# A change to a kernel

A Trainium2 kernel in Tile. Each change is traced through the code before it is run; then its result is given, and at the end why.

## The inputs

From the reference program:

~~~python
D_MODEL = 1024
BATCH = 1
SEQ = 1024
DEPTH = 1
CHUNK = 64
EPS = 1e-6
GLA_HEADS = 4
GLA_DK = 128
GLA_DV = 128
GLA_LOWRANK = 16
GLA_TAU = 16.0
GLA_QK = GLA_HEADS * GLA_DK
GLA_V = GLA_HEADS * GLA_DV
SGU_GROUPS = 4
SGU_GROUP_DIM = 128
SGU_BLOCK = 128
SGU_W = SGU_GROUPS * SGU_GROUP_DIM
PEER_HEADS = 8
PEER_DKEY = 256
PEER_NKEYS = 128
PEER_TOPK = 16
PEER_EXPERTS = PEER_NKEYS * PEER_NKEYS
PEER_TOKEN_BLOCK = 128
IN_COLS = (GLA_QK, GLA_QK, GLA_V, GLA_V, GLA_LOWRANK, SGU_W, SGU_W, D_MODEL, D_MODEL)
IN_WIDTH = sum(IN_COLS)
kernel_name = "hybrid_gla_sgu_peer_block"
_drawn_inputs = setup_inputs
def setup_inputs(seed: int = 0) -> dict:
    key = jax.random.key(seed)
    ks = jax.random.split(key, 24)
    f32 = jnp.float32
    L, D = DEPTH, D_MODEL
    nrm = lambda k, shape, scale: jax.random.normal(k, shape, f32) * scale
    return {
        "x": jax.random.normal(ks[0], (BATCH, SEQ, D), f32),
        "norm1_g": 1.0 + nrm(ks[1], (L, D), 0.02),
        "w_in": nrm(ks[2], (L, D, IN_WIDTH), D ** -0.5),
        "w_gate_up": nrm(ks[3], (L, GLA_LOWRANK, GLA_QK), GLA_LOWRANK ** -0.5),
        "b_gate": 1.0 + nrm(ks[4], (L, GLA_QK), 0.1),
        "gla_norm_g": 1.0 + nrm(ks[5], (L, GLA_V), 0.02),
        "sgu_ln_g": 1.0 + nrm(ks[6], (L, SGU_W), 0.02),
        "sgu_ln_b": nrm(ks[7], (L, SGU_W), 0.02),
        "sgu_w": nrm(ks[8], (L, SGU_GROUPS, SGU_BLOCK, SGU_BLOCK), 0.5 * SGU_BLOCK ** -0.5),
        "sgu_b": 1.0 + nrm(ks[9], (L, SGU_GROUPS, SGU_BLOCK), 0.02),
        "w_branch_a": nrm(ks[10], (L, GLA_V, D), GLA_V ** -0.5),
        "w_branch_b": nrm(ks[11], (L, SGU_W, D), SGU_W ** -0.5),
        "w_out": nrm(ks[12], (L, D, D), D ** -0.5),
        "norm2_g": 1.0 + nrm(ks[13], (L, D), 0.02),
        "peer_wq": nrm(ks[14], (L, D, PEER_HEADS * PEER_DKEY), D ** -0.5),
        "peer_k1": nrm(ks[15], (L, PEER_NKEYS, PEER_DKEY // 2), (PEER_DKEY // 2) ** -0.5),
        "peer_k2": nrm(ks[16], (L, PEER_NKEYS, PEER_DKEY // 2), (PEER_DKEY // 2) ** -0.5),
        "peer_u": nrm(ks[17], (L, PEER_EXPERTS, D), D ** -0.5),
        "peer_v": nrm(ks[18], (L, PEER_EXPERTS, D), PEER_HEADS ** -0.5),
        "final_g": 1.0 + nrm(ks[19], (D,), 0.02),
    }
def setup_inputs(seed=0):
    import zlib
    import numpy as np
    out = dict(_drawn_inputs(seed))
    spreads = {}
    factors = {'gla_norm_g': 64.664,
     'sgu_ln_g': 140.776,
     'sgu_ln_b': 138.804,
     'sgu_b': 65.345,
     'final_g': 22.737,
     'norm2_g': 20.09}
    for name, (base, spread) in spreads.items():
        noise = np.random.default_rng([zlib.crc32(name.encode()), seed]).standard_normal(out[name].shape)
        drawn = base * np.exp(spread * noise) if base else spread * noise
        out[name] = __import__('jax').numpy.asarray(drawn.astype(out[name].dtype))
    for name, factor in factors.items():
        out[name] = (out[name] * factor).astype(out[name].dtype)
    return out
~~~

## The kernel

This version passes the check below. Parts that the changes do not touch are left out, as marked.

~~~python
from contextlib import ExitStack
import concourse.bass as bass
import concourse.tile as tile
from concourse import mybir
from concourse.masks import make_identity
from concourse._compat import with_exitstack
F32 = mybir.dt.float32
F32R = mybir.dt.float32r
BF16 = mybir.dt.bfloat16
I32 = mybir.dt.int32
U32 = mybir.dt.uint32
AF = mybir.ActivationFunctionType
ALU = mybir.AluOpType
AX = mybir.AxisListType
SYNC = mybir.DependencyInfo(mybir.DependencyClass.Sync, mybir.DependencyReason.DATA)
NOSYNC = mybir.DependencyInfo(mybir.DependencyClass.NoSync, mybir.DependencyReason.DATA)
PSUM = bass.MemoryType.PSUM
DRAM = bass.MemoryType.DRAM
P = 128
T = 1024
D = 1024
DC = D // P
NBLK = T // P
EPS = 1e-6
HEADS = 8
TOPK = 16
HK = HEADS * TOPK
NEG = -3.0e38
GROUPS = ("gg", "ggd", "ddd")
HEAD = 72
GI = 4
GT = 32
G2 = 4
GVB = 6
RAWB = {"h": 3, "u": 2, "v": 2}
GUB = 5
GUX = 4
WZB = 2
ARB = 2
UAHEAD = (4, 2)
VAHEAD = 2
ROWV = (1, 3)
WRB = 2
TGB = 5
GAHEAD = 2
RATE_TOPK = 0.55
RATE_TOPK2 = 1.4
RATE_U = (0.35, 0.7, 0.65)
RATE_V = (0.2, 0.4, 0.3)
RATE_R = (0.25, 0.65)
RATE_G = 1.0
SCRATCH = 4096
RECTS = ((0, 1, 16), (1, 3, 8), (4, 4, 4), (8, 8, 1))
NCAND = sum(na * nb for _, na, nb in RECTS)
CH_SV, CH_K, CH_V, CH_R, CH_SU, CH_Q, CH_GA, CH_GB = 0, 4, 8, 12, 16, 20, 24, 32
@with_exitstack
def block_kernel(ctx: ExitStack, tc: tile.TileContext, a, out):
    nc = tc.nc
    kinds = "".join(GROUPS)
    DB = [b for b in range(NBLK) if kinds[b] == "d"]
    GB = [b for b in range(NBLK) if kinds[b] == "g"]
    ROWS = [GB[n] for n in ROWV]
    NB = len(DB)
    TB = NB * P
    const = ctx.enter_context(tc.tile_pool(name="const", bufs=1))
    keep = ctx.enter_context(tc.tile_pool(name="keep", bufs=1))
    dram = ctx.enter_context(tc.tile_pool(name="dram", bufs=1, space=DRAM))
    pmm = ctx.enter_context(tc.tile_pool(name="pmm", bufs=4, space=PSUM))
    gat = ctx.enter_context(tc.tile_pool(name="gat", bufs=1))
    fx0 = ctx.enter_context(ExitStack())
    pools = {"sm": fx0.enter_context(tc.tile_pool(name="psm", bufs=4, space=PSUM))}
    fr = fx0.enter_context(tc.tile_pool(name="fr", bufs=1))
    tkx = ctx.enter_context(ExitStack())
    kd = tkx.enter_context(tc.tile_pool(name="kd", bufs=1, side="right"))
    pools["gux"] = tkx.enter_context(tc.tile_pool(name="gux", bufs=1, side="right"))
    tk = tkx.enter_context(tc.tile_pool(name="tk", bufs=1, side="right"))
    ident = const.tile([P, P], F32, name="ident")
    make_identity(nc, ident)
    iota_f = const.tile([P, TOPK], BF16, name="iota_f")
    nc.gpsimd.iota(iota_f, pattern=[[1, TOPK]], base=0, channel_multiplier=0,
                   allow_small_or_imprecise_dtypes=True)
    h_d = [dram.tile([P, D], F32, name=f"h_d{b}") for b in range(NBLK)]
    n2_d = [dram.tile([P, D], F32, name=f"n2_d{b}") for b in range(NBLK)]
    s_d = [dram.tile([P, 2 * HEADS, P], F32, name=f"s_d{b}") for b in range(NBLK)]
    idx_f, ij, gate = {}, {}, {}
    for b in range(NBLK):
        if b in DB:
            ij[b] = kd.tile([P, 2, HK], F32, name=f"ij{b}")
        else:
            idx_f[b] = keep.tile([P, HK], F32, name=f"idx_f{b}")
        gate[b] = (kd if b in DB else keep).tile([P, HK], F32, name=f"gate{b}")
    g_d = {b: dram.tile([P // GT, P, P, GT], F32, name=f"g_d{b}") for b in DB}
    iota_r = const.tile([P, P], BF16, name="iota_r")
    nc.gpsimd.iota(iota_r, pattern=[[1, P]], base=0, channel_multiplier=0, allow_small_or_imprecise_dtypes=True)
    state0 = fr.tile([P, 4, P], F32, name="state", tag="state", bufs=2)
    nc.vector.memset(state0, 0.0)
    S = {"state": state0, "group": 0}
    last = {}
    def paced(ins):
        if "pe" in last:
            tc.add_manual_dep(ins.ins, last["pe"].name, SYNC, reason="pace")
        return ins.ins
    def queued(ins, engine):
        if engine in last:
            tc.add_manual_dep(ins.ins, last[engine].name, NOSYNC, reason="pace")
    def mm_ps(name):
        t = pmm.tile([P, 512], F32, name=name, tag="mm")
        return t
    def sm_ps(name):
        t = pools["sm"].tile([P, 512], F32, name=name, tag="sm")
        return t
    def rstd_of(pool, v, n, name):
        r = pool.tile([P, n], F32, name=name + "r", tag="nr", bufs=4)
        nc.vector.tensor_scalar(r.bitcast(I32), v.bitcast(I32), -0.5, float(0x5f3759df), op0=ALU.mult, op1=ALU.add)
        h = pool.tile([P, n], F32, name=name + "h", tag="nh", bufs=2)
        nc.vector.tensor_scalar(h, v, -0.5, None, op0=ALU.mult)
        q = pool.tile([P, n], F32, name=name + "q", tag="nq", bufs=2)
# ... lines 118 to 125 left out
    def var_tile(pool, n, name):
        return pool.tile([P, n], F32, name=name + "v", tag="nv", bufs=2)
    def square_half(pool, ss, x, half, junk):
        nc.scalar.activation(junk, x[:, half * 512:(half + 1) * 512], AF.Square, scale=D ** -0.5,
                             accum_out=ss[:, half:half + 1])
    def ss_tile(pool, name):
        return pool.tile([P, 2], F32, name=name + "ss", tag=name + "ss", bufs=4)
    def rstd_rows(pool, ss, name):
        v = var_tile(pool, 1, name)
        nc.vector.tensor_scalar(v, ss[:, 0:1], ss[:, 1:2], EPS, op0=ALU.add, op1=ALU.add)
        return rstd_of(pool, v, 1, name)
    def scale_rows(o, x, r, g):
        for half in range(2):
            hs = slice(half * 512, (half + 1) * 512)
            nc.vector.scalar_tensor_tensor(o[:, hs], x[:, hs], r, g[:, hs], op0=ALU.mult, op1=ALU.mult)
    def transpose_split(src, hi, lo, nch):
        for c0 in range(0, nch, 4):
            ps = sm_ps("tp")
            for c in range(4):
                nc.tensor.transpose(ps[:, c * P:(c + 1) * P], src[:, (c0 + c) * P:(c0 + c + 1) * P], ident)
            pv = ps.rearrange("p (c t) -> p c t", c=4)
            nc.scalar.activation(hi[:, c0:c0 + 4, :], pv, AF.Copy)
            nc.vector.tensor_tensor(lo[:, c0:c0 + 4, :], pv, hi[:, c0:c0 + 4, :].bitcast(F32), op=ALU.subtract)
    kT = const.tile([P, 2, P], F32, name="kT")
    wgb = fr.tile([17, 512], F32, name="wgb")
    wga = wgb
    mask = fr.tile([P, P], F32, name="mask")
# ... lines 153 to 156 left out
    ind = fr.tile([P, 2], F32, name="ind")
# ... lines 158 to 160 left out
    def bcast_row(pool, src, n, name, tag=None, bufs=1):
        t = pool.tile([P, n], F32, name=name, tag=tag or name, bufs=bufs)
        nc.sync.dma_start(t, src.to_broadcast([P, n]))
        return t
    wal = fr.tile([P, DC, 16], F32, name="wal")
    wsp = fr.tile([P, 4, P], F32, name="wsp")
    lnT = fr.tile([P, 2, 4], F32, name="lnT")
    sgb = fr.tile([P, 512], F32, name="sgb")
    gout = fr.tile([P, 512], F32, name="gout")
    def load_constants():
# ... lines 171 to 177 left out
        ones = fr.tile([P, P], F32, name="ones")
# ... lines 179 to 187 left out
    def front_all(groups, pump, after_group):
        TGM = max(len(g) for g in groups) * P
        fx = ExitStack()
        fp = fx.enter_context(tc.tile_pool(name="fp", bufs=1))
        wp = fx.enter_context(tc.tile_pool(name="wp", bufs=2))
        wk = fx.enter_context(tc.tile_pool(name="wk", bufs=2))
        def load_w(src, c0, n):
            hi = wp.tile([P, DC, n * P], F32R, name="whi", tag="whi")
            lo = wp.tile([P, DC, n * P], F32R, name="wlo", tag="wlo")
            for j in range(n):
                raw = wp.tile([P, DC, P], F32, name="wraw", tag="wraw", bufs=WRB)
                nc.sync.dma_start(raw, src[c0 + j])
                sl = slice(j * P, (j + 1) * P)
                nc.scalar.activation(hi[:, :, sl], raw, AF.Copy)
                eng = nc.gpsimd if S["group"] else nc.vector
                eng.tensor_tensor(lo[:, :, sl], raw, hi[:, :, sl].bitcast(F32), op=ALU.subtract)
            return hi, lo
        def mm3(ps, lh, ll, rh, rl, n, stop=True):
            for c in range(n):
                nc.tensor.matmul(ps, lh(c), rh(c), start=c == 0, stop=False)
                nc.tensor.matmul(ps, lh(c), rl(c), start=False, stop=False)
                mm = nc.tensor.matmul(ps, ll(c), rh(c), start=False, stop=stop and c == n - 1)
            last["pe"] = mm.ins
            pump(n * 3 * ps.shape[-1] / 2400.0)
        def pair(name, tag, n, TG):
            hi = fp.tile([P, n, TGM], F32R, name=name + "h", tag=tag + "h")
            lo = fp.tile([P, n, TGM], F32R, name=name + "l", tag=tag + "l")
            return hi[:, :, :TG], lo[:, :, :TG]
# ... lines 216 to 230 left out
        def proj_tr(G, src, c0, n, evac, m):
            mh, ml = m
            TG = G["TG"]
            for c2 in range(0, n, 2):
                hi, lo = load_w(src, c0 + c2, 2)
                for j in range(2):
                    sl = slice(j * P, (j + 1) * P)
                    ps = mm_ps("pt")
                    mm3(ps[:, :TG], lambda c: hi[:, c, sl], lambda c: lo[:, c, sl],
                        lambda c: mh[:, c, :], lambda c: ml[:, c, :], DC)
                    evac(c2 + j, ps[:, :TG])
        def per_block(G, name, tag):
            pairs = [fp.tile([P, 2, 512], F32, name=name, tag=f"{tag}{b}") for b in range(0, G["nb"], 2)]
            return [pairs[b // 2][:, b % 2, :] for b in range(G["nb"])]
        def sq():
            t = wk.tile([P, 512], BF16, name="sq", tag="sq", bufs=1)
            return t
        def norm1_load(G):
            G["kv"] = []
            xq = fp.tile([P, 1, D], F32, name="xq", tag="q")
            for b in range(G["nb"]):
                x = xq[:, b, :] if b < 1 else fp.tile([P, D], F32, name="xs", tag=f"s{2 * b - 2}")
                t0 = (G["g0"] + b) * P
                nc.sync.dma_start(x, a["x"][t0:t0 + P, :])
                G["kv"].append(x)
                if b == 0:
                    G["g1"] = bcast_row(fp, a["g1"], D, "g1", "grow")
        def norm1_rows(G, b):
            x = G["kv"][b]
            ss = ss_tile(wk, "r1")
            for half in range(2):
                square_half(wk, ss, x, half, sq())
            scale_rows(x, x, rstd_rows(wk, ss, "r1"), G["g1"])
        def norm1_tr(G):
            G["n1"] = pair("n1", "nA", DC, G["TG"])
            for b in range(G["nb"]):
                bl = slice(b * P, (b + 1) * P)
                transpose_split(G["kv"][b], G["n1"][0][:, :, bl], G["n1"][1][:, :, bl], DC)
        def sv_proj(G):
            G["sv"] = per_block(G, "sv", "s")
            proj_nat(G, a["wt"], CH_SV, lambda b, sl, ps: nc.scalar.activation(
                G["sv"][b][:, sl], ps, AF.Gelu_apprx_tanh), G["n1"])
        def sgu_block(G, b):
            sv, su, (ybh, ybl) = G["sv"][b], G["su"], G["yb"]
            st = wk.tile([P, 6], F32, name="st", tag="st")
            nc.vector.bn_stats(st, sv)
            mv = wk.tile([P, 2], F32, name="mv", tag="mv")
# ... lines 278 to 295 left out
        def decay_block(G, b):
            bl = slice(b * P, (b + 1) * P)
            zp = sm_ps("zp")
            nc.tensor.matmul(zp, G["alr"][:, bl], wga, start=True, stop=True)
            la = G["scr"][:, b, :]
            z = G["scr"][:, G["nb"] + b, :]
            nc.scalar.activation(z, zp, AF.Copy)
            nc.vector.scalar_tensor_tensor(la, z, -1.0, z, op0=ALU.mult, op1=ALU.min)
            return z, la
        def decay_ln(zl, la):
            nc.scalar.activation(la, la, AF.Exp)
            nc.scalar.activation(la, la, AF.Ln, bias=1.0)
            for z, l in zl:
                nc.vector.scalar_tensor_tensor(l, z, 0.0, l, op0=ALU.min, op1=ALU.subtract)
        def decay_rest(G, b, la):
            sp = sm_ps("sp")
            nc.tensor.matmul(sp, mask, la, start=True, stop=True)
            nc.scalar.activation(G["kd"][b], sp, AF.Exp, scale=1.0 / 16.0)
            tp = sm_ps("tot")
            for h in range(4):
                nc.tensor.matmul(tp[:, h * 2:h * 2 + 2], la[:, h * P:(h + 1) * P], ind, start=True, stop=True)
            dec = fp.tile([P, 8], F32, name="dec", tag=f"dec{b}")
            nc.scalar.activation(dec, tp[:, 0:8], AF.Exp, scale=1.0 / 16.0)
            G["dec"].append(dec)
        def state_block(G, b):
            kd, vv, dec = G["kd"][b], G["vv"][b], G["dec"][b]
            op = sm_ps("op")
            for ch in range(2):
# ... lines 324 to 328 left out
                new = fr.tile([P, 4, P], F32, name="state", tag="state", bufs=2)
# ... lines 330 to 338 left out
            ss = wk.tile([P, 4], F32, name="oss", tag="oss")
# ... lines 340 to 349 left out
        def branches(G):
            TG, nb, n1 = G["TG"], G["nb"], G["n1"]
            su = fp.tile([P, 4, TGM], F32, name="su", tag="q")
# ... lines 353 to 355 left out
            alr = fp.tile([17, TGM], F32, name="alr")
            nc.vector.memset(alr, 1.0)
            wah = wp.tile([P, DC, P], F32R, name="wah", tag="whi")
            wall = wp.tile([P, DC, P], F32R, name="wall", tag="wlo")
# ... lines 360 to 368 left out
            kvt = fp.tile([P, nb, D], F32, name="kv", tag="nBh")
            kv = [kvt[:, b, :] for b in range(nb)]
            G["scr"] = fp.tile([P, 2 * nb, 512], F32, name="scr", tag="nBl")
# ... lines 372 to 383 left out
            qT = fp.tile([P, 4, TGM], F32, name="qT", tag="q")
# ... lines 385 to 390 left out
            def r_evac(b, sl, ps):
                th = G["scr"][:, b, sl]
                nc.scalar.activation(th, ps, AF.Tanh, scale=0.5)
                rs = G["rs"][b][:, sl]
                nc.vector.scalar_tensor_tensor(rs, th, 1.0, ps, op0=ALU.add, op1=ALU.mult)
                nc.vector.tensor_tensor(rs, rs, gout[:, sl], op=ALU.mult)
# ... lines 397 to 402 left out
        def merge(G, nxt):
# ... lines 404 to 408 left out
            for c2 in range(0, DC, 2):
                tgs = {}
                for br, base in ((0, CH_GA), (1, CH_GB)):
                    def g_evac(j, ps):
                        tg = wk.tile([P, TGM], F32, name="tg", tag="tg", bufs=TGB)
                        nc.scalar.activation(tg[:, :TG], ps, AF.Tanh, scale=0.5)
                        tgs[br, j] = tg[:, :TG]
# ... lines 416 to 435 left out
            ht = [fp.tile([P, D], F32, name="ht", tag=("yah", "yal", "ybh", "ybl")[b]) for b in range(nb)]
# ... lines 437 to 442 left out
            def n2_tr(b):
                bl = slice(b * P, (b + 1) * P)
                transpose_split(ht[b], G["n2"][0][:, :, bl], G["n2"][1][:, :, bl], DC)
            for q2 in range(2):
                def o_evac(b, sl, ps):
                    hs = ht[b][:, q2 * 512 + sl.start:q2 * 512 + sl.stop]
                    nc.vector.scalar_tensor_tensor(hs, ps, 0.5, hs, op0=ALU.mult, op1=ALU.add)
                    if sl.start:
                        square_half(wk, ss[b], ht[b], q2, sq())
                    if q2 and sl.start:
                        nc.sync.dma_start(h_d[G["g0"] + b], ht[b])
                        scale_rows(ht[b], ht[b], rstd_rows(wk, ss[b], "r2"), g2)
                        nc.sync.dma_start(n2_d[G["g0"] + b], ht[b])
                        if not nxt and b:
                            n2_tr(b - 1)
# ... lines 458 to 463 left out
        def queries(G):
            TG, nb = G["TG"], G["nb"]
            late = []
            def scores():
                c, qp = late.pop(0)
                G["heads"] = (c + 1) // 2
                sps = sm_ps("sps")
                for b in range(nb):
                    nc.tensor.matmul(sps[:, b * P:(b + 1) * P], qp[:, b * P:(b + 1) * P], kT[:, c % 2, :],
                                     start=True, stop=True)
                sc = wk.tile([P, TGM], F32, name="sc", tag="tg", bufs=TGB)
                nc.scalar.activation(sc[:, :TG], sps[:, :TG], AF.Copy)
                for b in range(nb):
                    nc.sync.dma_start(s_d[G["g0"] + b][:, c, :], sc[:, b * P:(b + 1) * P])
            def q_evac(c, ps):
                qp = wk.tile([P, TGM], F32, name="qp", tag="tg", bufs=TGB)
                nc.scalar.activation(qp[:, :TG], ps, AF.Copy)
                if late:
                    scores()
                late.append((c, qp))
            proj_tr(G, a["wq"], 0, 2 * HEADS, q_evac, G["n2"])
            scores()
        Gs, g0 = [], 0
# ... lines 487 to 503 left out
    def top16(v, ix, s):
        n = s.shape[-1]
        nc.vector.max(v[:, 0:8], s)
        nc.vector.max_index(ix[:, 0:8], v[:, 0:8], s)
        s2 = tk.tile([P, P], F32, name="s2")
        nc.vector.match_replace(out=s2[:, :n], in_to_replace=v[:, 0:8], in_values=s, imm_value=NEG)
        nc.vector.max(v[:, 8:16], s2[:, :n])
        nc.vector.max_index(ix[:, 8:16], v[:, 8:16], s2[:, :n])
    def topk_steps(b, G):
        vals = tk.tile([P, HK], F32, name="vals")
        pos = tk.tile([P, HK], U32, name="pos")
        ix = tk.tile([P, 2, HK], U32, name="ix")
        xi = tk.tile([P, 2, HK], BF16, name="xi")
        ab = tk.tile([P, 2, HK], BF16, name="ab")
        yz = ij[b] if b in DB else tk.tile([P, 2, HK], F32, name="yz")
        sm = tk.tile([P, HEADS], F32, name="sm")
        rc = tk.tile([P, HEADS], F32, name="rc")
        v = tk.tile([P, HEADS, 2, TOPK], F32, name="v")
        cd = tk.tile([P, HEADS, NCAND], F32, name="cd")
        for h in range(HEADS):
# ... lines 524 to 526 left out
            s = tk.tile([P, 2, P], F32, name="s")
# ... lines 528 to 561 left out
        for h0 in range(0, HEADS, nh):
            hk = slice(h0 * TOPK, (h0 + nh) * TOPK)
            for half in range(2):
                eq = tk.tile([P, TOPK, nh * TOPK], BF16, name="eq", tag="cd")
                sh = [P, TOPK, nh * TOPK]
                nc.vector.tensor_tensor(eq, ab[:, half, hk].unsqueeze(1).to_broadcast(sh),
                                        iota_f.unsqueeze(2).to_broadcast(sh), op=ALU.is_equal)
                e4 = eq.rearrange("p j (h k) -> p j h k", h=nh)
                nc.vector.tensor_tensor(e4, e4, xi[:, half, hk].rearrange("p (h j) -> p j h", h=nh).unsqueeze(3)
                                        .to_broadcast([P, TOPK, nh, TOPK]), op=ALU.mult)
                nc.vector.tensor_reduce(yz[:, half, hk], eq.rearrange("p j k -> p k j"), axis=AX.X, op=ALU.add)
                yield 3.2
        if b in GB:
            nc.vector.scalar_tensor_tensor(idx_f[b], y, float(P), z, op0=ALU.mult, op1=ALU.add)
        g = gate[b].rearrange("p (h k) -> p h k", h=HEADS)
        vb = vals.rearrange("p (h k) -> p h k", h=HEADS)
        nc.vector.tensor_tensor(g, vb, vb[:, :, 0:1].to_broadcast([P, HEADS, TOPK]), op=ALU.subtract)
        nc.scalar.activation(gate[b], gate[b], AF.Exp)
        nc.vector.tensor_reduce(sm, g, axis=AX.X, op=ALU.add)
        nc.vector.reciprocal(rc, sm)
        nc.vector.tensor_tensor(g, g, rc.unsqueeze(2).to_broadcast([P, HEADS, TOPK]), op=ALU.mult)
        decoded.add(b)
        yield 1.5
    def gate_steps(gb, b):
        while b not in decoded:
            yield WAIT
        tp = sm_ps("gtp")
        for n, src in enumerate((ij[b][:, 0, :], ij[b][:, 1, :], gate[b])):
            queued(nc.tensor.transpose(tp[:, n * P:(n + 1) * P], src, ident), "pe")
        T = gb.tile([P, 3, P], F32, name="gT")
        queued(nc.scalar.activation(T[:, 0:3, :].rearrange("p n t -> p (n t)"), tp[:, 0:3 * P], AF.Copy), "act")
        yield 1.0
        st, late = [None], []
        def product():
            q, J, W = late.pop(0)
            ps = sm_ps("gp")
            for x in range(4):
                queued(nc.tensor.matmul(ps[:, x * P:(x + 1) * P], J[:, x, :], W[:, x, :], start=True, stop=True), "pe")
            t0 = 4 * q % GT
            if t0 == 0:
                st[0] = gb.tile([P, P, GT], F32, name="gst", bufs=3)
            queued(nc.scalar.activation(st[0][:, :, t0:t0 + 4], ps.rearrange("p (t i) -> p i t", t=4), AF.Copy), "act")
            if t0 + 4 == GT:
                nc.sync.dma_start(g_d[b][4 * q // GT], st[0])
        for q in range(P // 4):
            J = gb.tile([P, 4, P], F32, name="gJ", bufs=GAHEAD + 1)
            W = gb.tile([P, 4, P], F32, name="gW", bufs=GAHEAD + 1)
            qs = slice(4 * q, 4 * q + 4)
            queued(nc.vector.tensor_tensor(J, T[:, 1, qs].unsqueeze(2).to_broadcast([P, 4, P]),
                                           iota_r.unsqueeze(1).to_broadcast([P, 4, P]), op=ALU.is_equal), "dve")
            queued(nc.vector.tensor_tensor(W, T[:, 0, qs].unsqueeze(2).to_broadcast([P, 4, P]),
                                           iota_r.unsqueeze(1).to_broadcast([P, 4, P]), op=ALU.is_equal), "dve")
            for x in range(4):
                t = 4 * q + x
                queued(nc.scalar.activation(W[:, x, :], W[:, x, :], AF.Copy, scale=T[:, 2, t:t + 1]), "act")
            late.append((q, J, W))
            if len(late) > GAHEAD:
                product()
            yield 2.3
        while late:
            product()
        yield 0
    def finish(pool, b, x, fg, junk):
        ss = ss_tile(pool, "rf")
        for half in range(2):
            square_half(pool, ss, x, half, junk[:, half * 512:(half + 1) * 512])
        scale_rows(x, x, rstd_rows(pool, ss, "rf"), fg)
        nc.sync.dma_start(out[b * P:(b + 1) * P, :], x)
    ws, iTs, iis, wz, hvs, turn = {}, {}, {}, [], {}, [0]
    def start_v(gv):
        pools["gatv"] = gv
        for r in range(WZB):
            wz.append(gv.tile([P, 4, 64], F32, name=f"wz{r}"))
            nc.gpsimd.memset(wz[r], 0.0)
    def gv_tile():
        return pools["gatv"].tile([P, D], F32, name="gv", bufs=GVB)
    def gu_tile():
        turn[0] += 1
        if "gux" in pools and turn[0] % (GUB + GUX) < GUX:
            return pools["gux"].tile([P, D], F32, name="gux", bufs=GUX)
        return gat.tile([P, D], F32, name="gu", bufs=GUB)
    def final_g():
        return bcast_row(pools["gatv"], a["gf"], D, "fg", "gv", GVB)
    def gather_steps():
        def u_steps(b):
            while b not in decoded:
                yield WAIT
            ii = gat.tile([P, HK], I32, name="ii", bufs=2)
            nc.vector.tensor_copy(ii, idx_f[b])
            n2 = gat.tile([P, D], F32, name="gn2")
            nc.sync.dma_start(n2, n2_d[b])
            hv = hvs[b] = gat.tile([P, HK], F32, name="hv", bufs=4)
            us = []
            def dot():
                u, k = us.pop(0)
                queued(nc.vector.scalar_tensor_tensor(u, u, 1.0, n2, op0=ALU.mult, op1=ALU.mult,
                                                      accum_out=hv[:, k:k + 1]), "dve")
            def flush():
                while us:
                    dot()
            S["flush"] = flush
            iis[b] = ii
            for k in range(HK):
                u = gu_tile()
                paced(nc.gpsimd.indirect_dma_start(out=u, out_offset=None, in_=a["pu"],
                                                   in_offset=bass.IndirectOffsetOnAxis(ap=ii[:, k:k + 1], axis=0)))
                us.append((u, k))
                if len(us) > UAHEAD["gux" not in pools]:
                    dot()
                yield 1.4
            while us:
                dot()
            ws[b] = None
            yield 0
        def weights_of(b):
            gv = pools["gatv"]
            w = gv.tile([P, HK], F32, name="w", bufs=2)
            nc.scalar.activation(w, hvs[b], AF.Gelu_apprx_tanh)
            nc.vector.tensor_tensor(w, w, gate[b], op=ALU.mult)
            ws[b] = w
            if b in ROWS:
                return
            tp = mm_ps("wtp")
            queued(nc.tensor.transpose(tp[:, 0:P], idx_f[b], ident), "pe")
            iTs[b] = gv.tile([P, P], I32, name="iT", bufs=2)
            queued(nc.scalar.activation(iTs[b], tp[:, 0:P], AF.Copy), "act")
            tp = mm_ps("wtp")
            queued(nc.tensor.transpose(tp[:, 0:P], w, ident), "pe")
            wT = gv.tile([P, 32, 4], F32, name="wT", bufs=2)
            queued(nc.scalar.activation(wT.rearrange("p t g -> p g t"),
                                        tp[:, 0:P].rearrange("p (g t) -> p g t", g=4), AF.Copy), "act")
            ws[b] = wT
        def v_rows(b):
            weights_of(b)
            w = ws[b]
            res = gat.tile([P, D], F32, name="rh", tag="gu", bufs=GUB)
            nc.sync.dma_start(res, h_d[b])
            acc = pools["pr"].tile([P, 2, 512], F32, name="racc").rearrange("p a d -> p (a d)")
            vs, src = [], [res]
            def add():
                v, k = vs.pop(0)
                o = res_out() if k == HK - 1 else acc
                queued(nc.vector.scalar_tensor_tensor(o, v, w[:, k:k + 1], src[0], op0=ALU.mult, op1=ALU.add), "dve")
                src[0] = o
            def res_out():
                return gat.tile([P, D], F32, name="rres", tag="gu", bufs=GUB)
            for k in range(HK):
                v = gv_tile() if k % 2 else gat.tile([P, D], F32, name="gr", tag="gu", bufs=GUB)
                paced(nc.gpsimd.indirect_dma_start(out=v, out_offset=None, in_=a["pv"],
                                                   in_offset=bass.IndirectOffsetOnAxis(ap=iis[b][:, k:k + 1], axis=0)))
                vs.append((v, k))
                if len(vs) > (VAHEAD if q_v.its or q_u.its else 2 * VAHEAD):
                    add()
                yield 1.4
            while vs:
                add()
            finish(gat, b, src[0], final_g(), acc)
            yield 0
        def v_steps(b):
            acc = pools["gv"].tile([P, 2, 512], F32, name="gacc")
            def weights(r):
                z = wz[r % WZB]
                queued(nc.scalar.activation(z[:, :, 31:32], ws[b][:, r, :].unsqueeze(2), AF.Copy), "act")
            def products(r, g0, vs):
                z = wz[r % WZB]
                for dh in range(2):
                    for x, v in enumerate(vs):
                        g = g0 + x
                        queued(nc.tensor.matmul(acc[32 * g:32 * g + 32, dh, :], z[:, g, 31 - r:63 - r],
                                                v[:, dh * 512:(dh + 1) * 512], start=r == 0, stop=r == 31,
                                                tile_position=(0, 32 * g)), "pe")
            weights_of(b)
            prev = None
            for n in range(64):
                r, g0 = n // 2, n % 2 * 2
                if g0 == 0:
                    weights(r)
                vs = []
                for g in (g0, g0 + 1):
                    v = gv_tile()
                    t = 32 * g + r
                    paced(nc.gpsimd.indirect_dma_start(out=v, out_offset=None, in_=a["pv"],
                                                       in_offset=bass.IndirectOffsetOnAxis(ap=iTs[b][:, t:t + 1], axis=0)))
                    vs.append(v)
                    yield 1.4
                if prev is not None:
                    products(*prev)
                prev = r, g0, vs
            products(*prev)
            yield 0
            res = gat.tile([P, D], F32, name="gres", tag="gu", bufs=GUB)
            nc.sync.dma_start(res, h_d[b])
            flat = acc.rearrange("p a d -> p (a d)")
            nc.vector.tensor_tensor(res, res, flat, op=ALU.add)
            finish(gat, b, res, final_g(), flat)
            yield 0
        def all_u():
            for b in GB:
                yield from u_steps(b)
            q_r.rate = RATE_R[1]
        def all_r():
            for b in ROWS:
                while b not in ws or "pr" not in pools:
                    yield WAIT
                yield from v_rows(b)
        def all_v():
            for b in GB:
                if b not in ROWS:
                    while b not in ws or "gatv" not in pools:
                        yield WAIT
                    yield from v_steps(b)
        return all_u(), all_v(), all_r()
    queues = []
    WAIT = object()
    class Queue:
        def __init__(self, rate, turns=False):
            self.its, self.rate, self.credit, self.turns = [], rate, 0.0, turns
            queues.append(self)
        def run(self, us):
            self.credit = min(self.credit, 0.0) + us * self.rate if not self.its else self.credit + us * self.rate
            waits = 0
            while self.its and self.credit > 0 and waits < len(self.its):
                c = next(self.its[0], None)
                if c is None:
                    self.its.pop(0)
                    continue
                if c is WAIT:
                    waits += 1
                else:
                    waits = 0
                    self.credit -= c
                if self.turns:
                    self.its.append(self.its.pop(0))
            if waits:
                self.credit = min(self.credit, 0.0)
    def pump(us):
        for q in queues:
            q.run(us)
    def drain():
        while any(q.its for q in queues):
            pump(10.0)
    def dense(pump):
        TP = TB // 2 if TB > 512 else TB
        NP = TB // TP
        with tc.tile_pool(name="dn", bufs=1) as dn, ExitStack() as dvx:
            nh = dn.tile([P, DC, TB], F32R, name="dnh")
            nl = dn.tile([P, DC, TB], F32R, name="dnl")
            raws = {}
            def split(pool, dst, src):
                n = 2 if dst == "u" else GI
                hi = pool.tile([P, D], F32R, name=dst + "h", tag=dst + "h", bufs=n)
                lo = pool.tile([P, D], F32R, name=dst + "l", tag=dst + "l", bufs=n)
                raw = raws[dst].tile([P, D], F32, name="raw" + dst, bufs=RAWB["h" if raws["u"] is not raws.get("v") else dst])
                nc.sync.dma_start(raw, src)
                nc.scalar.activation(hi, raw, AF.Copy)
                last["dve"] = nc.vector.tensor_tensor(lo, raw, hi.bitcast(F32), op=ALU.subtract).ins
                return hi, lo
            a_d = [dram.tile([P, TB], F32, name=f"a_d{i}") for i in range(HEAD)]
            def h_phase(i):
                uh, ul = split(dn, "u", a["ut"][i])
                A = dn.tile([P, TB], F32, name="A", bufs=2)
                for p in range(NP):
                    ts_ = slice(p * TP, (p + 1) * TP)
                    ps = mm_ps("hp")
                    for c in range(DC):
                        cs = slice(c * P, (c + 1) * P)
                        nc.tensor.matmul(ps[:, :TP], uh[:, cs], nh[:, c, ts_], start=c == 0, stop=False)
                        nc.tensor.matmul(ps[:, :TP], uh[:, cs], nl[:, c, ts_], start=False, stop=False)
                        mm = nc.tensor.matmul(ps[:, :TP], ul[:, cs], nh[:, c, ts_], start=False, stop=c == DC - 1)
                    last["pe"] = mm.ins
                    last["act"] = nc.scalar.activation(A[:, ts_], ps[:, :TP], AF.Gelu_apprx_tanh).ins
                    pump(DC * 3 * (TP / 2400.0 + 0.012))
                return A
            with tc.tile_pool(name="gb", bufs=1) as gb:
                raws["u"] = gb
                q_g = Queue(RATE_G)
                q_g.its.extend(gate_steps(gb, b) for b in DB)
                for bb in range(NB):
                    n2 = gb.tile([P, D], F32, name="dn2", tag="gst", bufs=3)
                    nc.sync.dma_start(n2, n2_d[DB[bb]])
                    bl = slice(bb * P, (bb + 1) * P)
                    transpose_split(n2, nh[:, :, bl], nl[:, :, bl], DC)
                for i in range(HEAD):
                    nc.sync.dma_start(a_d[i], h_phase(i))
                while q_g.its or q_topk.its:
                    q_topk.run(5.0)
                    q_g.run(5.0)
            del pools["gux"]
            S["flush"]()
            tkx.close()
            fx1.close()
            pools["pr"] = px.enter_context(tc.tile_pool(name="pr", bufs=1, space=PSUM))
            q_u.rate, q_v.rate = RATE_U[2], RATE_V[2]
            dv = raws["u"] = raws["v"] = dvx.enter_context(tc.tile_pool(name="dv", bufs=1))
            acc = [dv.tile([P, D], F32, name=f"dacc{b}") for b in range(NB)]
            for b in range(NB):
                nc.sync.dma_start(acc[b], h_d[DB[b]])
            held = {}
            def gates(i):
                at = i // G2
                if held.get("at") != at:
                    G = dv.tile([P, NB, P // GT, G2, GT], F32, name="G", bufs=2)
                    for s in range(NB):
                        nc.sync.dma_start(G[:, s].rearrange("p q i t -> p q (i t)"),
                                          g_d[DB[s]][:, :, at * G2:(at + 1) * G2, :].rearrange("q j i t -> j q (i t)"))
                    held["at"], held["G"] = at, G
                return held["G"][:, :, :, i % G2, :]
            def gated(i, A):
                G = gates(i)
                ah = dv.tile([P, TB], F32R, name="ah", bufs=GI + 1)
                al = dv.tile([P, TB], F32R, name="al", bufs=GI + 1)
                v = A.rearrange("p (s q t) -> p s q t", s=NB, q=P // GT)
                nc.vector.tensor_tensor(v, v, G, op=ALU.mult)
                last["act"] = nc.scalar.activation(ah, A, AF.Copy).ins
                last["dve"] = nc.vector.tensor_tensor(al, A, ah.bitcast(F32), op=ALU.subtract).ins
                return ah, al
            def v_phase(group, done=lambda b: None):
                for b in range(NB):
                    bl = slice(b * P, (b + 1) * P)
                    for dh in range(2):
                        ds_ = slice(dh * 512, (dh + 1) * 512)
                        ps = mm_ps("vp")
                        n = len(group)
                        for x, (ah, al, vh, vl) in enumerate(group):
                            nc.tensor.matmul(ps, ah[:, bl], vh[:, ds_], start=x == 0, stop=False)
                            nc.tensor.matmul(ps, ah[:, bl], vl[:, ds_], start=False, stop=False)
                            mm = nc.tensor.matmul(ps, al[:, bl], vh[:, ds_], start=False, stop=x == n - 1)
                        last["pe"] = mm.ins
                        pump(n * 3 * (512 / 2400.0 + 0.014))
                        last["dve"] = nc.vector.tensor_tensor(acc[b][:, ds_], acc[b][:, ds_], ps, op=ALU.add).ins
                    done(b)
            pairs = sorted(range(P // G2), key=lambda n: (n + 0.5) / HEAD if n * G2 < HEAD
                           else (n - HEAD // G2 + 0.5) / (P - HEAD))
            order = [n * G2 + x for n in pairs for x in range(G2)]
            prev, cur = None, []
            for n, i in enumerate(order):
                if i < HEAD:
                    A = dv.tile([P, TB], F32, name="Ar", bufs=ARB)
                    nc.sync.dma_start(A, a_d[i])
                else:
                    A = h_phase(i)
                ah, al = gated(i, A)
                if not cur and prev is not None:
                    v_phase(prev)
                vh, vl = split(dv, "v", a["pv"][i * P:(i + 1) * P, :])
                cur.append((ah, al, vh, vl))
                if len(cur) == GI or n == P - 1:
                    prev, cur = cur, []
            fg = bcast_row(dn, a["gf"], D, "fg", "uh", 2)
            v_phase(prev, lambda b: finish(dn, DB[b], acc[b], fg,
                                           dv.tile([P, D], F32, name="fj", tag="rawu", bufs=RAWB["u"])))
    q_topk, q_u, q_v, q_r = Queue(RATE_TOPK), Queue(RATE_U[0]), Queue(RATE_V[0]), Queue(RATE_R[0])
    decoded = set()
    def after_group(G):
        q_topk.its.extend(topk_steps(b, G) for b in range(G["g0"], G["g0"] + G["nb"]))
    for q, it in zip((q_u, q_v, q_r), gather_steps()):
        q.its.append(it)
    fx = front_all(GROUPS, pump, after_group)
    fx.close()
    fx0.close()
    q_topk.rate, q_u.rate, q_v.rate = RATE_TOPK2, RATE_U[1], RATE_V[1]
    with tc.tile_pool(name="pgv", bufs=1, space=PSUM) as pgv, ExitStack() as px:
        pools["gv"] = pgv
        fx1 = px.enter_context(ExitStack())
        pools["sm"] = fx1.enter_context(tc.tile_pool(name="psm2", bufs=2, space=PSUM))
        start_v(ctx.enter_context(tc.tile_pool(name="gatv", bufs=1)))
# ... lines 928 to 930 left out
def layouts(i):
    import numpy as np
    def c(x):
        return np.ascontiguousarray(x)
    def chunks(w):
        n = w.shape[1] // P
        return c(w.reshape(DC, P, n, P).transpose(2, 1, 0, 3))
    r = {k: np.asarray(v) for k, v in i.items()}
    w = r["w_in"][0]
    q, k, v, rr, al, su, sv, ga, gb = np.split(w, np.cumsum([512, 512, 512, 512, 16, 512, 512, 1024])[:8], axis=1)
    wt = chunks(np.concatenate([sv, k, v, rr, su, q, ga, gb], axis=1))
    wab = np.concatenate([r["w_branch_a"][0], r["w_branch_b"][0]], axis=0)
    u = r["peer_u"][0]
    return {
        "x": c(r["x"][0]),
        "wt": wt,
        "walr": c(al.reshape(DC, P, 16).transpose(1, 0, 2)),
        "w_ga": c(np.concatenate([r["w_gate_up"][0], r["b_gate"]], axis=0)),
        "wab": chunks(wab),
        "wo": chunks(r["w_out"][0]),
        "wq": chunks(r["peer_wq"][0]),
        "kT": c(np.stack([r["peer_k1"][0].T, r["peer_k2"][0].T], axis=1)),
        "g1": c(r["norm1_g"]),
        "g2": c(r["norm2_g"]),
        "gf": c(r["final_g"][None]),
        "lnT": c(np.stack([r["sgu_ln_g"], r["sgu_ln_b"]]).reshape(2, 4, P).transpose(2, 0, 1)),
        "gla_g": c(r["gla_norm_g"]),
# ... lines 958 to 963 left out
def kernel(**inputs):
# ... lines 965 to 968 left out
    for name, x in layouts(inputs).items():
        arrays["in_" + name] = x
        args[name] = nc.dram_tensor("in_" + name, x.shape, mybir.dt.from_np(x.dtype), kind="ExternalInput").ap()
    y = nc.dram_tensor("out_y", (T, D), F32, kind="ExternalOutput").ap()
# ... lines 973 to 977 left out
~~~

## The check

Each version is built for the chip and then run in the instruction-level simulator with its race detector on. The run must end, and the outputs must be finite and agree with the reference within bounds. A version can fail by a data race, a semaphore race, a deadlock, NaN or inf, wrong values, a read of memory that it has not written, or a refusal by the build. The simulator fills memory that was never written with NaN and refuses most reads of bytes that still belong to an earlier tile. Tile gives a tile its slot at its first write; tiles of one tag take their slots in the order in which the code first writes them, while other ready work may be reordered; a deadlock over slots is found when the kernel is built.

## Change 1, to the kernel above

~~~diff
--- before.py
+++ after.py
@@ -26,28 +26,24 @@
 TOPK = 16
 HK = HEADS * TOPK
 NEG = -3.0e38
-GROUPS = ("gg", "ggd", "ddd")
+GROUPS = ("gg", "gdd", "ddd")
 HEAD = 72
 GI = 4
 GT = 32
 G2 = 4
-GVB = 6
-RAWB = {"h": 3, "u": 2, "v": 2}
+GVB = 3
+RAWB = 3
 GUB = 5
 GUX = 4
-WZB = 2
-ARB = 2
 UAHEAD = (4, 2)
 VAHEAD = 2
-ROWV = (1, 3)
 WRB = 2
 TGB = 5
 GAHEAD = 2
 RATE_TOPK = 0.55
 RATE_TOPK2 = 1.4
-RATE_U = (0.35, 0.7, 0.65)
-RATE_V = (0.2, 0.4, 0.3)
-RATE_R = (0.25, 0.65)
+RATE_U = (0.35, 0.7, 0.4)
+RATE_R = (0.4, 0.6)
 RATE_G = 1.0
 SCRATCH = 4096
 RECTS = ((0, 1, 16), (1, 3, 8), (4, 4, 4), (8, 8, 1))
@@ -59,7 +55,6 @@
     kinds = "".join(GROUPS)
     DB = [b for b in range(NBLK) if kinds[b] == "d"]
     GB = [b for b in range(NBLK) if kinds[b] == "g"]
-    ROWS = [GB[n] for n in ROWV]
     NB = len(DB)
     TB = NB * P
     const = ctx.enter_context(tc.tile_pool(name="const", bufs=1))
@@ -599,7 +594,7 @@
                 queued(nc.tensor.matmul(ps[:, x * P:(x + 1) * P], J[:, x, :], W[:, x, :], start=True, stop=True), "pe")
             t0 = 4 * q % GT
             if t0 == 0:
-                st[0] = gb.tile([P, P, GT], F32, name="gst", bufs=3)
+                st[0] = gb.tile([P, P, GT], F32, name="gst", bufs=2)
             queued(nc.scalar.activation(st[0][:, :, t0:t0 + 4], ps.rearrange("p (t i) -> p i t", t=4), AF.Copy), "act")
             if t0 + 4 == GT:
                 nc.sync.dma_start(g_d[b][4 * q // GT], st[0])
@@ -627,12 +622,9 @@
             square_half(pool, ss, x, half, junk[:, half * 512:(half + 1) * 512])
         scale_rows(x, x, rstd_rows(pool, ss, "rf"), fg)
         nc.sync.dma_start(out[b * P:(b + 1) * P, :], x)
-    ws, iTs, iis, wz, hvs, turn = {}, {}, {}, [], {}, [0]
+    ws, iis, hvs, turn = {}, {}, {}, [0]
     def start_v(gv):
         pools["gatv"] = gv
-        for r in range(WZB):
-            wz.append(gv.tile([P, 4, 64], F32, name=f"wz{r}"))
-            nc.gpsimd.memset(wz[r], 0.0)
     def gv_tile():
         return pools["gatv"].tile([P, D], F32, name="gv", bufs=GVB)
     def gu_tile():
@@ -646,7 +638,7 @@
         def u_steps(b):
             while b not in decoded:
                 yield WAIT
-            ii = gat.tile([P, HK], I32, name="ii", bufs=2)
+            ii = gat.tile([P, HK], I32, name="ii", bufs=len(GB))
             nc.vector.tensor_copy(ii, idx_f[b])
             n2 = gat.tile([P, D], F32, name="gn2")
             nc.sync.dma_start(n2, n2_d[b])
@@ -679,18 +671,6 @@
             nc.scalar.activation(w, hvs[b], AF.Gelu_apprx_tanh)
             nc.vector.tensor_tensor(w, w, gate[b], op=ALU.mult)
             ws[b] = w
-            if b in ROWS:
-                return
-            tp = mm_ps("wtp")
-            queued(nc.tensor.transpose(tp[:, 0:P], idx_f[b], ident), "pe")
-            iTs[b] = gv.tile([P, P], I32, name="iT", bufs=2)
-            queued(nc.scalar.activation(iTs[b], tp[:, 0:P], AF.Copy), "act")
-            tp = mm_ps("wtp")
-            queued(nc.tensor.transpose(tp[:, 0:P], w, ident), "pe")
-            wT = gv.tile([P, 32, 4], F32, name="wT", bufs=2)
-            queued(nc.scalar.activation(wT.rearrange("p t g -> p g t"),
-                                        tp[:, 0:P].rearrange("p (g t) -> p g t", g=4), AF.Copy), "act")
-            ws[b] = wT
         def v_rows(b):
             weights_of(b)
             w = ws[b]
@@ -710,67 +690,23 @@
                 paced(nc.gpsimd.indirect_dma_start(out=v, out_offset=None, in_=a["pv"],
                                                    in_offset=bass.IndirectOffsetOnAxis(ap=iis[b][:, k:k + 1], axis=0)))
                 vs.append((v, k))
-                if len(vs) > (VAHEAD if q_v.its or q_u.its else 2 * VAHEAD):
+                if len(vs) > (VAHEAD if q_u.its else 2 * VAHEAD):
                     add()
                 yield 1.4
             while vs:
                 add()
             finish(gat, b, src[0], final_g(), acc)
             yield 0
-        def v_steps(b):
-            acc = pools["gv"].tile([P, 2, 512], F32, name="gacc")
-            def weights(r):
-                z = wz[r % WZB]
-                queued(nc.scalar.activation(z[:, :, 31:32], ws[b][:, r, :].unsqueeze(2), AF.Copy), "act")
-            def products(r, g0, vs):
-                z = wz[r % WZB]
-                for dh in range(2):
-                    for x, v in enumerate(vs):
-                        g = g0 + x
-                        queued(nc.tensor.matmul(acc[32 * g:32 * g + 32, dh, :], z[:, g, 31 - r:63 - r],
-                                                v[:, dh * 512:(dh + 1) * 512], start=r == 0, stop=r == 31,
-                                                tile_position=(0, 32 * g)), "pe")
-            weights_of(b)
-            prev = None
-            for n in range(64):
-                r, g0 = n // 2, n % 2 * 2
-                if g0 == 0:
-                    weights(r)
-                vs = []
-                for g in (g0, g0 + 1):
-                    v = gv_tile()
-                    t = 32 * g + r
-                    paced(nc.gpsimd.indirect_dma_start(out=v, out_offset=None, in_=a["pv"],
-                                                       in_offset=bass.IndirectOffsetOnAxis(ap=iTs[b][:, t:t + 1], axis=0)))
-                    vs.append(v)
-                    yield 1.4
-                if prev is not None:
-                    products(*prev)
-                prev = r, g0, vs
-            products(*prev)
-            yield 0
-            res = gat.tile([P, D], F32, name="gres", tag="gu", bufs=GUB)
-            nc.sync.dma_start(res, h_d[b])
-            flat = acc.rearrange("p a d -> p (a d)")
-            nc.vector.tensor_tensor(res, res, flat, op=ALU.add)
-            finish(gat, b, res, final_g(), flat)
-            yield 0
         def all_u():
             for b in GB:
                 yield from u_steps(b)
             q_r.rate = RATE_R[1]
         def all_r():
-            for b in ROWS:
+            for b in GB:
                 while b not in ws or "pr" not in pools:
                     yield WAIT
                 yield from v_rows(b)
-        def all_v():
-            for b in GB:
-                if b not in ROWS:
-                    while b not in ws or "gatv" not in pools:
-                        yield WAIT
-                    yield from v_steps(b)
-        return all_u(), all_v(), all_r()
+        return all_u(), all_r()
     queues = []
     WAIT = object()
     class Queue:
@@ -811,7 +747,7 @@
                 n = 2 if dst == "u" else GI
                 hi = pool.tile([P, D], F32R, name=dst + "h", tag=dst + "h", bufs=n)
                 lo = pool.tile([P, D], F32R, name=dst + "l", tag=dst + "l", bufs=n)
-                raw = raws[dst].tile([P, D], F32, name="raw" + dst, bufs=RAWB["h" if raws["u"] is not raws.get("v") else dst])
+                raw = raws[dst].tile([P, D], F32, name="raw" + dst, tag="raw", bufs=RAWB)
                 nc.sync.dma_start(raw, src)
                 nc.scalar.activation(hi, raw, AF.Copy)
                 last["dve"] = nc.vector.tensor_tensor(lo, raw, hi.bitcast(F32), op=ALU.subtract).ins
@@ -819,7 +755,7 @@
             a_d = [dram.tile([P, TB], F32, name=f"a_d{i}") for i in range(HEAD)]
             def h_phase(i):
                 uh, ul = split(dn, "u", a["ut"][i])
-                A = dn.tile([P, TB], F32, name="A", bufs=2)
+                A = dn.tile([P, TB], F32, name="A", bufs=3)
                 for p in range(NP):
                     ts_ = slice(p * TP, (p + 1) * TP)
                     ps = mm_ps("hp")
@@ -837,7 +773,7 @@
                 q_g = Queue(RATE_G)
                 q_g.its.extend(gate_steps(gb, b) for b in DB)
                 for bb in range(NB):
-                    n2 = gb.tile([P, D], F32, name="dn2", tag="gst", bufs=3)
+                    n2 = gb.tile([P, D], F32, name="dn2", tag="gst", bufs=2)
                     nc.sync.dma_start(n2, n2_d[DB[bb]])
                     bl = slice(bb * P, (bb + 1) * P)
                     transpose_split(n2, nh[:, :, bl], nl[:, :, bl], DC)
@@ -851,7 +787,7 @@
             tkx.close()
             fx1.close()
             pools["pr"] = px.enter_context(tc.tile_pool(name="pr", bufs=1, space=PSUM))
-            q_u.rate, q_v.rate = RATE_U[2], RATE_V[2]
+            q_u.rate = RATE_U[2]
             dv = raws["u"] = raws["v"] = dvx.enter_context(tc.tile_pool(name="dv", bufs=1))
             acc = [dv.tile([P, D], F32, name=f"dacc{b}") for b in range(NB)]
             for b in range(NB):
@@ -896,7 +832,7 @@
             prev, cur = None, []
             for n, i in enumerate(order):
                 if i < HEAD:
-                    A = dv.tile([P, TB], F32, name="Ar", bufs=ARB)
+                    A = dn.tile([P, TB], F32, name="Ar", tag="A", bufs=3)
                     nc.sync.dma_start(A, a_d[i])
                 else:
                     A = h_phase(i)
@@ -909,21 +845,20 @@
                     prev, cur = cur, []
             fg = bcast_row(dn, a["gf"], D, "fg", "uh", 2)
             v_phase(prev, lambda b: finish(dn, DB[b], acc[b], fg,
-                                           dv.tile([P, D], F32, name="fj", tag="rawu", bufs=RAWB["u"])))
-    q_topk, q_u, q_v, q_r = Queue(RATE_TOPK), Queue(RATE_U[0]), Queue(RATE_V[0]), Queue(RATE_R[0])
+                                           dv.tile([P, D], F32, name="fj", tag="raw", bufs=RAWB)))
+    q_topk, q_u, q_r = Queue(RATE_TOPK), Queue(RATE_U[0]), Queue(RATE_R[0])
     decoded = set()
     def after_group(G):
         q_topk.its.extend(topk_steps(b, G) for b in range(G["g0"], G["g0"] + G["nb"]))
-    for q, it in zip((q_u, q_v, q_r), gather_steps()):
+    for q, it in zip((q_u, q_r), gather_steps()):
         q.its.append(it)
     fx = front_all(GROUPS, pump, after_group)
     fx.close()
     fx0.close()
-    q_topk.rate, q_u.rate, q_v.rate = RATE_TOPK2, RATE_U[1], RATE_V[1]
-    with tc.tile_pool(name="pgv", bufs=1, space=PSUM) as pgv, ExitStack() as px:
-        pools["gv"] = pgv
+    q_topk.rate, q_u.rate = RATE_TOPK2, RATE_U[1]
+    with ExitStack() as px:
         fx1 = px.enter_context(ExitStack())
-        pools["sm"] = fx1.enter_context(tc.tile_pool(name="psm2", bufs=2, space=PSUM))
+        pools["sm"] = fx1.enter_context(tc.tile_pool(name="psm2", bufs=4, space=PSUM))
         start_v(ctx.enter_context(tc.tile_pool(name="gatv", bufs=1)))
         dense(pump)
         last.clear()
~~~

### Trace

Step 1. The diff in order.
- Constants: GROUPS gives kinds `gggddddd`. GVB goes 6→3, RAWB becomes the integer 3, and WZB, ARB, ROWV and RATE_V go.
- `ROWS` goes.
- Tag `gst`: 3→2 slots, in `gate_steps` and in `dn2`.
- `start_v` loses the `wz` tiles and their memsets.
- Tag `ii`: 2→len(GB)=3.
- `weights_of` loses the transposes, `iT` and `wT`.
- `v_rows` tests only `q_u.its`; `v_steps` and `all_v` go; `all_r` covers every GB block.
- `split`: one tag `raw`, 3 slots. `A`: 2→3 slots; `Ar` moves into dn under tag `A`; `fj` uses `raw`.
- Pool pgv goes; psm2 has 4 slots.

Step 2. Shapes. DB=[3,4,5,6,7], GB=[0,1,2], NB=5, TB=640. `TP = TB // 2 if TB > 512` gives TP=320, NP=2. In `h_phase` each `ps[:, :TP]` spans 1280 bytes, inside one 2048-byte bank. p=0 covers columns 0..319 and p=1 covers 320..639, so all of A is written before `a_d` or `gated` reads it. Each p takes its own `mm` tile, with start on c=0 and stop on c=7. Front groups stay at most three blocks, so TGM remains 384.

Step 3. Does any view still assume four dense blocks? `A.rearrange(... s=NB, q=P // GT)` is 5·4·32=640. `G` is [P,5,4,4,32]; the slice at i%4 gives [P,5,4,32], matching v. All five s are loaded by `for s in range(NB)`. `nh`/`nl` are filled for bb=0..4, columns 0..639. `v_phase` runs b=0..4, the last on ah columns 512..639. `acc` has five tiles, each loaded from `h_d[DB[b]]`. `finish` then writes output blocks 3..7. Every dimension agrees.

Step 4. Who covers output blocks 0..2? `all_r` iterates GB, and each `v_rows(b)` ends in `finish(gat, b, ...)`. `idx_f` and `gate` for 0..2 live in keep, while `ij` and `gate` for 3..7 live in kd. kd closes with `tkx.close()`, after `while q_g.its or q_topk.its` has run both queues empty. Block 3, formerly gathered, now has `ij[3]`, `gate[3]` and `g_d[3]` through the same `b in DB` tests. The unprinted part of topk_steps is not judged here.

Step 5. PSUM. In front: pmm 4 + psm 4 = 8 banks. Then `fx0.close()`, and pmm 4 + psm2 4 = 8. After `fx1.close()`, `pr` takes two banks for `racc`: 6. The readers of pools["sm"] in this phase are `transpose_split` and `gate_steps`, both finished before that close. pools["gv"] has no reader left. One `racc` slot serves three sequential `v_rows`; the next first add must follow the junk writes of the previous `finish`, an order that follows from slot release. Each add has one PSUM tensor input at most (src) and v in SBUF, which is what the Trainium skill's PSUM page permits VectorE.

Step 6. Could an `ii` tile be overwritten while still needed? `iis[b]` is now read by the V gathers of blocks 0, 1 and 2, which start only once "pr" exists, possibly after `u_steps(2)` has written its tile. Three tiles in three slots: none is reused. `hv` has 4 slots for three tiles. `w` has 2 and each is finished within its own block, since the third `w` waits only on block 0's adds, emitted earlier.

Step 7. Slots of `gv`, now 3. After q_u empties, the bound is 4 pending. At k=7 the emitted adds reach k=2; odd tiles 1, 3, 5 hold the slots and tile 7 needs tile 1's, whose add came at k=5. At k=9 it needs tile 3's, added at k=7. At k=127 it needs tile 121's, added at k=125. With bound 2 the adds are closer. `final_g()` takes its slot after `while vs: add()`, so all earlier readers are already in the stream. No cycle.

Step 8. Slots of `gu`, 5. While q_u runs without gux, `UAHEAD[1]`=2 leaves two u tiles undotted, three momentarily. In `v_rows` before its first add there are `rh`, tile 0 and (at k=2) tile 2: 2+3=5. Conversely, a third u arriving after k=1 finds 3+2=5. Then add(0) frees `rh` and tile 0. After q_u ends, k=4 holds `rh`, tiles 0, 2, 4: 4. In the middle of the run there are at most three even tiles. At the end `rres` comes when the pending tiles are nearly gone, even with the old u tiles. Each wait points to an instruction already emitted.

Step 9. Does the shared tag `raw` stall? Each raw is read at once by the `hi` copy and the `lo` subtract in the same `split`, so three slots only limit prefetch. In `dense` the head uses gb's own pool and the later part uses dv. `fj` is written by `square_half` into both halves after all splits. Tag `A`: `Ar` or `A` is finished by `gated` in its own iteration; in the head it is finished by the store to `a_d`. The default tag equals the name, as the earlier `tag="rawu"` against name "rawu" shows, so `A` and `Ar` share three slots of 2560 bytes.

Step 10. `gst` with two slots: five `dn2` tiles are each consumed by `transpose_split` before the next load is emitted. A `gst` tile takes eight products and then its DMA; the tile after next reuses it. The eight products cover t0=0..28 step 4, so no byte stored is unwritten.

Step 11. Space, late part, in bytes. dn: nh+nl 40960, uh+ul 16384, A 7680 = 65024. dv: dacc 20480, G 20480, ah/al 25600, vh/vl 32768, raw 12288 = 111616. Outside: const 1824, keep 3072, gat 1536+4096+2048+20480=28160, gatv 12288+1024=13312 = 46368. Total 223008, plus small norm tiles. The earlier version: dn 53248, dv 106496, outside 1824+4096+27648+29696=63264, total 223008 with the same small tiles. It is equal, so it fits where the earlier one did.

Step 12. Space, head part. dn grows 11776 and kd 1536; gb shrinks 16384, gatv 16384, keep 1024; gat grows 512. Net is about 20 KB less. In front the change is kd +1536, gat +512, keep −1024: +1024 bytes. Its total cannot be formed, because the tiles of branches, merge and others are partly left out; this remains the open risk.

Step 13. Names. `q_v`, `ROWS`, `wz`, `iTs`, `WZB`, `ARB` and `all_v` have no printed use left, and RAWB is nowhere indexed. `zip((q_u, q_r), gather_steps())` pairs two with two. `q_r` waits until "pr" exists, and dense sets it before the trailing lines; the lines after `last.clear()` are left out. Removing `v_steps` removes its matmuls together with all their readers.

Step 14. Weighing. Arithmetic for block 3 moves to the split fp32r path already used for 4..7, and blocks 0 and 2 move to fp32 row adds already used for 1 and 3; neither loosens precision visibly. The riskiest new access is the late V gather through `iis[b]` for all of GB, closed by `bufs=len(GB)`. A pass is expected, with the front's 1 KB growth as the residual doubt.

Verdict before the run: it passes the check (chance of passing: 88 in 100).

### Result

The version passed the check.

## Why change 1 passed

A near version deadlocked:

~~~text
DeadlockException: Deadlock detected!
Tile ii_16833 (needed by I-16834, InstTensorCopy from kernel.py::642) is waiting for a slot of tag 'ii' (without tag= or offset=, a tile's tag is its name) of pool 'gat' (bufs=2); all of that tag's slots are held by ii_11888, ii_4235.
Tile Ar_20180 (needed by I-20181, InstDMACopy from kernel.py::836) is waiting for a slot of tag 'A' of pool 'dn' (bufs=3); all of that tag's slots are held by Ar_20135, Ar_20154, Ar_20167.
If the tiles on a line above must be live at the same time, raise bufs= for their tag or give some of them another tag.
  line 908, in kernel: with tile.TileContext(nc, schedule_with_timeline_sim=True) as tc:
~~~

From that version to this one:

~~~diff
--- before.py
+++ after.py
@@ -639,5 +639,5 @@
             while b not in decoded:
                 yield WAIT
-            ii = gat.tile([P, HK], I32, name="ii", bufs=2)
+            ii = gat.tile([P, HK], I32, name="ii", bufs=len(GB))
             nc.vector.tensor_copy(ii, idx_f[b])
             n2 = gat.tile([P, D], F32, name="gn2")
~~~

The easiest place to break is the life of `iis[b]`. With `ROWS` gone, `all_r` covers every block of `GB=[0,1,2]`, so each `ii` is read again by the V gathers of `v_rows`. Those are emitted only once "pr" exists, after the head. `u_steps(2)` can first write its `ii` before that. Three index tiles are then live together, and `bufs=len(GB)` gives three slots, so none waits.

The near version differs only in `bufs=2`. Its message shows the `ii` needed by I-16834, the `InstTensorCopy` of `nc.vector.tensor_copy(ii, idx_f[b])`, waiting while `ii_11888` and `ii_4235` hold both slots. These are likely blocks 0 and 1, kept for V gathers that come later in the program. The `Ar` line is likely the knock-on: stalled work no longer frees the three `A` slots. The message does not name the link that closes the cycle.

In the kernel before the change two slots sufficed. Only blocks 1 and 3 were in `ROWS`; blocks 0 and 2 took V indices from `iTs`, so their `ii` was free after the U gathers, and block 3 could take such a slot.

The deciding rule: a tile whose tag's slots are all held waits for a slot until a holder's last access, read or write, is done. The build fails, so nothing reaches a chip.

The trace in hindsight. The forecast was right. Step 6 decided it: three `ii` tiles in three slots, all still wanted by late V gathers. Recounted: 223008 bytes in the late part both before and after, a head part 19968 bytes smaller, and gv tile 127 waiting on tile 121, added at k=125. Step 4 left the unprinted part of `topk_steps` unjudged, and step 12 could not total the front; the pass settles both for the simulator, including the front's 1024 bytes of growth.

To carry over. When a change makes more blocks reuse an index tile in a later phase, count how many such tiles are live before that phase's readers are emitted, and compare the count with the tag's `bufs`.
